# A change to a kernel

A Trainium2 kernel in raw Bass. Each change is traced through the code before it is run; then its result is given, and at the end why.

## The inputs

From the reference program:

~~~python
D_MODEL = 1024
BATCH = 1
SEQ = 256
DEPTH = 1
CHUNK = 64
SG_BLOCK = 128
A_WIDTH = 1024
A_GROUPS = 8
A_GROUP_DIM = A_WIDTH // A_GROUPS
B_WIDTH = 1024
B_GROUPS = 8
CONV_WIDTH = 3
D_FF = 4 * D_MODEL
N_BRANCHES = 2
EPS = 1e-6
IN_COLS = 2 * A_WIDTH + 3 * B_WIDTH + N_BRANCHES * D_MODEL
DEPTH_2 = 2
Q_BLOCK = 128
ROPE_THETA = 500000.0
NORM_EPS = 1e-6
N_MIXERS = 2
DA_HEADS = 8
DA_HEAD_DIM = D_MODEL // (2 * DA_HEADS)
DA_ROT = DA_HEAD_DIM // 4
MLA_HEADS = 16
MLA_Q_RANK = 384
MLA_KV_RANK = 256
MLA_NOPE = 64
MLA_ROPE = 32
MLA_V = 64
FFN_HIDDEN = 2816
N_DA_LAYERS = (DEPTH_2 + N_MIXERS - 1) // N_MIXERS
N_MLA_LAYERS = DEPTH_2 // N_MIXERS
_drawn_inputs = setup_inputs
def setup_inputs(seed=0):
    out = dict(first_inputs(seed))
    for name, value in second_inputs(seed + 1).items():
        if name != "x":
            out[name + "_2"] = value
    return out
def setup_inputs(seed=0):
    import zlib
    import numpy as np
    out = dict(_drawn_inputs(seed))
    spreads = {}
    factors = {'b_gate': 8.0,
     'attn_norm_g_2': 5.714,
     'ffn_norm_g_2': 7.228,
     'da_lam_q1_2': 8.0,
     'da_lam_k1_2': 3.233,
     'da_lam_q2_2': 2.768,
     'da_subln_g_2': 7.923,
     'mla_q_norm_g_2': 25.026,
     'mla_kv_norm_g_2': 30.852,
     'ffn_conv_b_2': 6.789,
     'final_norm_g_2': 32.211}
    for name, (base, spread) in spreads.items():
        noise = np.random.default_rng([zlib.crc32(name.encode()), seed]).standard_normal(out[name].shape)
        drawn = base * np.exp(spread * noise) if base else spread * noise
        out[name] = __import__('jax').numpy.asarray(drawn.astype(out[name].dtype))
    for name, factor in factors.items():
        out[name] = (out[name] * factor).astype(out[name].dtype)
    return out
~~~

## The kernel

This version passes the check below. Parts that the changes do not touch are left out, as marked.

~~~python
from contextlib import ExitStack
import concourse.bass as bass
from concourse import mybir
import numpy as np
ALU = mybir.AluOpType
ACT = mybir.ActivationFunctionType
AX = mybir.AxisListType
F32 = mybir.dt.float32
F32R = mybir.dt.float32r
P = 128
SEQ = 256
TT = SEQ // P
D = 1024
KT = D // P
EPS = 1e-6
# ... lines 16 to 19 left out
FFN = 2816
FB = FFN // P
DA_HEADS, DA_DIM = 8, 64
DA_ROT = DA_DIM // 4
LAMBDA_INIT = 0.2
MLA_HEADS, NOPE, ROPE, MLA_V = 16, 64, 32, 64
Q_RANK, KV_RANK = 384, 256
HEAD = NOPE + ROPE
THETA = 500000.0
RING = 4
# ... lines 30 to 32 left out
PAIR = 2 * P
# ... lines 34 to 36 left out
COL = {}
_at = 0
for _name, _rows in VEC_ROWS:
    COL[_name] = _at
# ... lines 41 to 45 left out
VEC_COLS = VEC_AT[5]
def conv_col(layer, tap):
    return VEC_AT[1 + 2 * layer + tap // 2] + CONV_ROWS * (tap % 2)
N_V, N_MIX, N_GATE, N_OUT, N_FF = 0, 4, 20, 36, 40
FF_UNITS = D_FF // PAIR
N_DA = N_FF + 2 * FF_UNITS
N_WO = N_DA + 12
N_FFN0 = N_WO + 4
N_MLA = N_FFN0 + 2 * FB
N_UKV = N_MLA + 3
N_UQ = N_UKV + 2
N_WO2 = N_UQ + 8
N_FFN1 = N_WO2 + 4
# ... lines 59 to 70 stand in the diff
    return 2 * j + 3 if j < units - 2 else units + j
def chunk_words(n):
    n0 = gated_stage(n)
    if n0 is not None:
        return D if is_down(n - n0) else KT * PAIR
# ... lines 76 to 80 left out
def gated_stage(n):
    return next((n0 for n0 in (N_FFN0, N_FFN1) if n0 <= n < n0 + 2 * FB), None)
def raw_slot(n):
    n0 = gated_stage(n)
    return n % RAW if n0 is None else n % RAW + RAW * ((n - n0) % 4 // 2)
def loads(n):
    n0 = gated_stage(n)
# ... lines 88 to 94 left out
def constants():
    ident = np.eye(P, dtype=np.float32)
    rots, tables = [], []
    for rot, starts in ((DA_ROT, (0, DA_DIM)), (ROPE, (NOPE,))):
        half = rot // 2
# ... lines 100 to 111 left out
        rots.append(r)
        tables += [cos, sin]
# ... lines 114 to 121 stand in the diff
    def mark(self, ins):
        ins.then_inc(self.sem, 1)
        self.n += 1
        return self.base + self.n
    def wait(self, value):
        self.eng.wait_ge(self.sem, value)
# ... lines 128 to 135 left out
def build(nc, a, out):
    ctx = ExitStack()
    with ctx:
        def sb(name, shape, dt=F32, scope=ctx):
            return scope.enter_context(nc.sbuf_tensor(name, shape, dt))
        def sem(name):
            return ctx.enter_context(nc.semaphore(name))
        raw = sb("raw", [P, RAW, SLOT])
        whl = sb("whl", [P, RING, 2, SLOT], F32R)
        xT = sb("xT", [P, KT, SEQ])
        hT = sb("hT", [P, KT, 2, SEQ], F32R)
        hf = sb("hf", [P, KT, SEQ])
        lat = sb("lat", [P, 5, 2, SEQ], F32R)
        zT = lat[:, 0:4, :, :].rearrange("p (a b) h s -> p a b h s", a=2)
        const = sb("const", [P, CONST_COLS])
        ident = const[:, 0:P]
        rot_da, rot_mla = const[:, P:2 * P], const[:, 2 * P:3 * P]
        cos_da, sin_da, cos_mla, sin_mla = [const[:, 3 * P + SEQ * k:3 * P + SEQ * (k + 1)] for k in range(4)]
        ones = {w: sb(f"ones_{w}", [P, P]) for w in (D, Q_RANK, KV_RANK)}
        vcol = sb("vcol", [P, VEC_COLS])
        subln = sb("subln", [P, 1])
        ss = sb("ss", [P, 2, SEQ])
        std = sb("std", [P, 2, SEQ])
        rstd = sb("rstd", [P, 2, SEQ])
        t_act = sb("t_act", [P, 2, 2, SEQ])
        t_dve = sb("t_dve", [P, 2, 2, SEQ])
        conv_in = sb("conv_in", [P, 2, 2, SEQ + 2])
        conv_out = sb("conv_out", [P, 2, 2, SEQ])
# ... lines 164 to 171 stand in the diff
        base_m = ExitStack()
        mT = sb("mT", [P, KT, 2, SEQ], F32R, base_m)
        base_m.close()
        base_one = ExitStack()
        mixed = hf
        vtok = sb("vtok", [P, TT, D], F32, base_one)
# ... lines 178 to 200 left out
        sq_gain = v_sb[:].rearrange("p t (a s) -> p (t a) s", s=SEQ)
        otok = hf[:].rearrange("p a b -> p (a b)").rearrange("p (t d) -> p t d", t=TT)
        opair = hf[:].rearrange("p a b -> p (a b)").rearrange("p (t c b e) -> p t c b e", t=TT, c=4, b=2)
        bank = [ctx.enter_context(nc.psum_tensor(f"bank{i}", [P, 2, SEQ], F32)) for i in range(RING)]
        up = [ctx.enter_context(nc.psum_tensor(f"up{i}", [P, 2, SEQ], F32)) for i in range(2)]
        px = ctx.enter_context(nc.psum_tensor("px", [P, 2, SEQ], F32))
        py = ctx.enter_context(nc.psum_tensor("py", [P, 2, SEQ], F32))
# ... lines 208 to 210 left out
        chunk_used = sem("chunk_used")
        bank_free = [sem(f"bank_free{b}") for b in range(RING)]
        x_landed, ws_landed, vec_landed, const_landed, bsb_landed, lam_landed = [
            sem(s) for s in ("x_landed", "ws_landed", "vec_landed", "const_landed", "bsb_landed", "lam_landed")]
        x_turned, x_read = sem("x_turned"), sem("x_read")
        vec_turned, vec_read = sem("vec_turned"), sem("vec_read")
        ws_turned, ws_read = sem("ws_turned"), sem("ws_read")
        const_set = sem("const_set")
        lam_sum, lam_exp = sem("lam_sum"), sem("lam_exp")
        dve_step, act_step = sem("dve_step"), sem("act_step")
        sq_ready = sem("sq_ready")
# ... lines 222 to 227 stand in the diff
        a_f, a_hi, a_ready = sem("a_f"), sem("a_hi"), sem("a_ready")
        c_hi, c_ready = sem("c_hi"), sem("c_ready")
        m_f, m_hi, m_ready = sem("m_f"), sem("m_hi"), sem("m_ready")
        ffs = [{k: sem(f"{k}{l}") for k in ("up_read", "conv_b", "conv_g", "silu", "z_f", "z_hi", "z_ready", "sum_done",
                                     "x_done")}
               for l in range(3)]
        rot_done, rope_done = sem("rot_done"), sem("rope_done")
        score_done, neg_max, prob_ready, attn_ready = [
            sem(s) for s in ("score_done", "neg_max", "prob_ready", "attn_ready")]
        turn_done, turn_read, pv_done, o_ready = [sem(s) for s in ("turn_done", "turn_read", "pv_done", "o_ready")]
        osq_ready, ostd_ready, of_ready, o_turned, o_hi, om_ready = [
            sem(s) for s in ("osq_ready", "ostd_ready", "of_ready", "o_turned", "o_hi", "om_ready")]
        lat_sq, lat_mean, lat_std, lat_hi, lat_ready = [
            sem(s) for s in ("lat_sq", "lat_mean", "lat_std", "lat_hi", "lat_ready")]
        kpe_rot, kpe_ready, kpe_spread = sem("kpe_rot"), sem("kpe_ready"), sem("kpe_spread")
        kv_done, k_read, v_read, ov_read = sem("kv_done"), sem("k_read"), sem("v_read"), sem("ov_read")
        y_ready, y_turned, y_read, y_stored = sem("y_ready"), sem("y_turned"), sem("y_read"), sem("y_stored")
# ... lines 245 to 251 left out
            return bank[0:2] if h == DA_HEADS - 1 else up
        def column(name, k0):
# ... lines 254 to 259 stand in the diff
        @block.sync
        def _(sp):
# ... lines 262 to 269 left out
            def load(n, src, i=0):
                _, kts, cols = src.shape
                dst = landing(n)[:, 0:kts * cols].rearrange("p (t c) -> p t c", c=cols)
# ... lines 273 to 319 left out
            def load_ffn(n0, units, load_up, load_down):
                for j in range(3):
                    load_up(n0 + j, j)
                with sp.Fori(0, units // 2 - 2) as i:
                    load_down(n0 + 3, i * 2, i)
# ... lines 325 to 332 stand in the diff
                dst = landing(n).rearrange("p (t h c) -> p t h c", h=2, c=P)
                slot_free(n, i)
                for h in range(2):
                    sp.dma_start(dst[:, :, h, :], w[:, :, h, bass.ds(j * P, P)]).then_inc(landed[raw_slot(n)], 16)
# ... lines 337 to 363 left out
        def _(pe):
# ... lines 365 to 397 left out
            def project_tokens(n, src, first=None, half=None):
                b = take(n) if half in (None, 0) else bank[bank_of(n)]
                order = [(t, kt) for t in range(TT) for kt in range(KT) if half in (None, t)]
                if first is not None:
                    order.sort(key=lambda at: at[1])
                for t, kt in order:
                    if first is not None and t == 0:
                        first(kt)
                    last = tokens(b[:, t, :], n, weight(n, 0, PAIR, kt, 0, PAIR), weight(n, 1, PAIR, kt, 0, PAIR),
                                  hi_lo(src, kt), t, t == 0 and kt == 0, kt == KT - 1)
                if half in (None, 1):
# ... lines 409 to 416 stand in the diff
                    pe.wait_ge(sq_ready, sum(SQUARES[:k + 1]))
# ... lines 418 to 427 stand in the diff
                    last = nc.tensor.transpose(py[:, 1, t * P:(t + 1) * P], rstd[:, half, t * P:(t + 1) * P], ident)
                last.then_inc(r_turned, 1)
            pe.wait_ge(x_landed, 16)
            pe.wait_ge(const_landed, 16)
            for b in range(KT // 2):
# ... lines 433 to 487 left out
            def ffn(l, n0, units, kts, k):
                f = ffs[l]
                def up_unit(j, m, q, i=0, first=None):
                    n = n0 + m
                    pe.wait_ge(lo_ready, i * RING + (n + 1))
                    if not (isinstance(j, int) and j < 2):
                        pe.wait_ge(f["up_read"], j - 1)
                    order = [(b, kt) for b in range(2) for kt in range(KT)]
                    if first is not None:
                        order.sort(key=lambda at: at[1])
                    for b, kt in order:
                        if first is not None and b == 0:
                            first(kt)
                        last = columns(up[q][:, b, :], n, PAIR, kt, b * P, P, hi_lo(hT, kt),
                                       b == 0 and kt == 0, kt == KT - 1)
                    last.then_inc(chunk_used, 1)
                def down_unit(j, m, q, i=0):
                    n = n0 + m
                    pe.wait_ge(lo_ready, i * RING + (n + 1))
                    pe.wait_ge(f["z_ready"], j + 1)
                    begin = isinstance(j, int) and j == 0
# ... lines 509 to 516 stand in the diff
                    last.then_inc(chunk_used, 1)
                up_unit(0, 0, 0, first=h_tile(k))
                mean(k)
                up_unit(1, 1, 1)
                up_unit(2, 2, 0)
                down_unit(0, 3, 0)
                up_unit(3, 4, 1)
                down_unit(1, 5, 1)
                up_unit(4, 6, 0)
                with pe.Fori(1, units // 2 - 2) as i:
                    down_unit(i * 2, 3, 0, i)
# ... lines 528 to 535 stand in the diff
            ffn(0, N_FF, FF_UNITS, 2, FF)
            def rotate(r, rot, rows):
                n = rope_chunks[r]
                pe.wait_ge(bank_free[bank_of(n)], uses(n) + 1)
                if r > 0:
                    pe.wait_ge(rope_done, r)
                mm(bank[2][0:rows, :, :], rot[0:rows, 0:rows], t_dve[0:rows, r % 2, :, :],
                   start=True, stop=True).then_inc(rot_done, 1)
# ... lines 544 to 557 left out
            def scores(banks, q, k):
                for b, qc, kc in zip(banks, q, k):
                    dst = b[:].rearrange("p a b -> p (a b)")
# ... lines 561 to 589 left out
                last.then_inc(o_turned, 1)
            for j in range(5):
# ... lines 592 to 599 stand in the diff
                    da_scores(one)
                if j == 4:
                    da_scores(one + 1)
                if proj and j > 0:
# ... lines 604 to 630 stand in the diff
            da_outputs(2)
            da_outputs(3)
# ... lines 633 to 643 left out
            def latent_mean(half, w, tiles, ready):
                pe.wait_ge(lat_sq, ready)
                for tile in tiles:
                    last = mm(px[:, half, :], ones[w][:], tile, start=tile is tiles[0], stop=tile is tiles[-1])
                last.then_inc(lat_mean, 1)
# ... lines 649 to 652 left out
            for c in range(2):
                n = N_UKV + c
                pe.wait_ge(lo_ready, n + 1)
                for b in range(RING):
# ... lines 657 to 660 left out
                    for j in range(2):
                        for kt in range(2):
# ... lines 663 to 671 stand in the diff
                    turn_reciprocal(1)
                for t in range(TT):
                    if c == 0:
                        pe.wait_ge(ffs[1]["up_read"], FB)
                    else:
                        pe.wait_ge(v_read, t + 1)
                    for kt in range(2):
                        w_hi, w_lo = [whl[:, n % RING, part, kt * D:(kt + 1) * D].rearrange(
                            "p (h s e) -> p h s e", s=2, e=MLA_V)[:, :, 1, :] for part in range(2)]
                        last = tokens(up[t][:], n, w_hi, w_lo, hi_lo(lat, 3 + kt), t, kt == 0, kt == 1)
                    if t == 0:
# ... lines 683 to 688 stand in the diff
                    pe.wait_ge(prob_ready, DA_HEADS + h - 1)
                scores([up[h % 2]], [q_sb[0:HEAD, h, :]], [k_sb[0:HEAD, h, :]])
# ... lines 691 to 709 left out
            for c in range(12):
                n, s_one, w_one = N_UQ + c, 2 * (c - 2), 2 * (c - 3)
                proj, rot, sc, wt, ot = [lag <= c < 8 + lag for lag in range(5)]
# ... lines 713 to 745 left out
        def _(act):
            step = Steps(act, act_step)
            fn = nc.scalar.activation
            def split_hi(n, i=0):
                if isinstance(i, int):
                    n, i = n + i * RING, 0
                if n >= N_END:
                    return
                slot, w = n % RING, chunk_words(n)
                act.wait_ge(landed[raw_slot(n)], i * landed_per_pass(n) + landed_count(n))
                if not (isinstance(i, int) and n + i * RING < RING):
                    act.wait_ge(chunk_used, i * RING + (n - RING + 1))
                fn(whl[:, slot, 0, 0:w], landing(n)[:, 0:w], ACT.Copy).then_inc(hi_ready, 1)
            def squares(k, pair_ready):
                fn(eps[:, 1:2], eps[:, 0:1], ACT.Sqrt)
                for c in range(4):
# ... lines 762 to 774 stand in the diff
                    fn(hT[:, kt, 0, :], hf[:, kt, :], ACT.Copy).then_inc(h_hi, 1)
            def round_x(c, gain):
                for kt in (2 * c, 2 * c + 1):
# ... lines 778 to 786 stand in the diff
            act.wait_ge(const_set, 1)
            split_hi(0)
            squares(0, lambda c: act.wait_ge(x_read, c + 1))
# ... lines 790 to 795 stand in the diff
                n = N_V + c
                split_hi(n + LEAD)
                free_wait(n)
                fn(vtok[:, :, c * PAIR:(c + 1) * PAIR], bank[c][:], ACT.Gelu).then_inc(bank_free[c], 1)
# ... lines 800 to 802 left out
            for t in range(TT):
                if t > 0:
                    act.wait_ge(v_sq, t)
                fn(t_flat, vtok[:, t, :], ACT.Square, accum_out=vstat[:, 0, t:t + 1]).then_inc(v_sq, 1)
# ... lines 807 to 829 left out
            with act.Fori(0, 4) as i:
                for s in range(4):
                    n = N_GATE + s
                    split_hi(n + LEAD, i)
                    if s % 2 == 0:
                        free_wait(n, i)
                        for b in range(2):
                            ins = fn(t_act[:, s // 2, b, :], bank[s][:, b, :], ACT.Sigmoid,
                                     bias=vcol[:, bass.ds(i * 2 + (COL["b_gate"] + KT * (s // 2) + b), 1)])
                        ins.then_inc(bank_free[s], 1)
                act.wait_ge(m_f, i + 1)
                fn(mT[:, bass.ds(i * 2, 2), 0, :], t_dve[:, 0, :, :], ACT.Copy).then_inc(m_hi, 1)
            def square_stage(n0, gain):
                for c in range(4):
                    n = n0 + c
                    split_hi(n + LEAD)
                    act.wait_ge(bank_free[n % RING], uses(n) + 1)
                    round_x(c, gain)
                    square_x(c)
            def ffn(l, n0, units, k, gain=None):
                f = ffs[l]
# ... lines 851 to 857 stand in the diff
                    if l == 0:
# ... lines 859 to 884 stand in the diff
                with act.Fori(0, whole) as i:
                    unit(i * 2 + 3, 4, i)
                    unit(i * 2 + 4, 6, i)
# ... lines 888 to 896 stand in the diff
                else:
# ... lines 898 to 909 stand in the diff
                if h >= 2:
                    if g < DA_HEADS:
# ... lines 912 to 914 left out
                for c, b in enumerate(banks):
                    flat = b[:].rearrange("p a b -> p (a b)")
                    for t, cols in enumerate((slice(0, P), slice(P, 3 * P))):
                        k = 2 * c + t
                        ins = fn(prob[:, h % 2, c, cols], flat[:, cols], ACT.Exp, bias=stat[:, h % 4, k:k + 1],
# ... lines 920 to 948 left out
            for j in range(5):
# ... lines 950 to 952 left out
                if att:
                    free_wait(n - 1)
                    for t in range(TT):
                        ins = fn(v_sb[:, t, (j - 1) * PAIR:j * PAIR], bank[bank_of(n - 1)][:, t, :],
# ... lines 957 to 968 left out
                if proj:
                    split_hi(n + 1 + LEAD)
# ... lines 971 to 973 left out
                    take_turned(one)
                if j == 4:
# ... lines 976 to 981 stand in the diff
                    round_outputs(0)
# ... lines 983 to 1049 left out
        def _(dve):
            step = Steps(dve, dve_step)
            tt, ts, stt, copy = (nc.vector.tensor_tensor, nc.vector.tensor_scalar, nc.vector.scalar_tensor_tensor,
                                 nc.vector.tensor_copy)
            def split_lo(n, i=0):
                if isinstance(i, int):
                    n, i = n + i * RING, 0
                if n >= N_END:
                    return
                slot, w = n % RING, chunk_words(n)
                dve.wait_ge(hi_ready, i * RING + (n + 1))
                tt(whl[:, slot, 1, 0:w], landing(n)[:, 0:w], whl[:, slot, 0, 0:w].bitcast(F32),
                   ALU.subtract).then_inc(lo_ready, 1)
            def chunk_wait(n, i=0):
                dve.wait_ge(chunk_used, i * RING + (n + 1))
            def add_squares(k, c):
                dve.wait_ge(sq_ready, sum(SQUARES[:k]) + c + 1)
                ins = tt(ss[:], ss[:], sq[c - 1], ALU.add)
                if c == 1:
                    step.wait(step.mark(ins))
                else:
                    ins.then_inc(ss_ready, 1)
# ... lines 1072 to 1090 stand in the diff
            def gain(name, kt):
                c = COL[name] + kt
                return vcol[:, c:c + 1]
            def normalise(name):
                def lo(kt):
                    dve.wait_ge(h_hi, kt + 1)
                    tt(hT[:, kt, 1, :], hf[:, kt, :], hT[:, kt, 0, :].bitcast(F32), ALU.subtract).then_inc(h_ready, 1)
# ... lines 1098 to 1102 left out
                lo(KT - 1)
            def rest_x(k, c, gain):
                for kt in (2 * c, 2 * c + 1):
                    dve.wait_ge(h_hi, KT * k + kt + 1)
                    stt(hT[:, kt, 1, :], xT[:, kt, :], gain(kt), hT[:, kt, 0, :].bitcast(F32), ALU.mult,
# ... lines 1108 to 1114 stand in the diff
            nc.vector.memset(conv_in[:, :, :, 0:2], 0.0).then_inc(const_set, 1)
            for b in range(KT // 2):
                dve.wait_ge(x_turned, b + 1)
                copy(xT[:, 2 * b:2 * b + 2, :], bank[b][:]).then_inc(x_read, 1)
            dve.wait_ge(vec_turned, 1)
            vec = step.mark(copy(vcol[:], py[:].rearrange("p a b -> p (a b)")[:, 0:VEC_COLS]))
            split_lo(0)
            sum_squares(0)
            step.wait(vec)
# ... lines 1124 to 1129 stand in the diff
            for u in range(2):
                dve.wait_ge(ws_turned, u + 1)
# ... lines 1132 to 1135 left out
            for j in range(2):
                step.wait(step.mark(tt(lam_rows[:, 2 * j, :], lam_rows[:, 2 * j, :], lam_rows[:, 2 * j + 1, :], ALU.mult)))
                ins = nc.vector.tensor_reduce(lam[:, j:j + 1], lam_rows[:, 2 * j, :], AX.X, ALU.add)
# ... lines 1139 to 1202 left out
            with dve.Fori(0, 4) as i:
# ... lines 1204 to 1212 left out
                tt(t_dve[:, 0, :, :], conv_out[:, 0, :, :], conv_out[:, 1, :, :], ALU.add).then_inc(m_f, 1)
# ... lines 1214 to 1216 left out
            def square_stage(n0, k, gain):
                for c in range(4):
                    n = n0 + c
                    split_lo(n + LEAD)
                    chunk_wait(n)
# ... lines 1222 to 1233 stand in the diff
                    chunk_wait(n0 + m, i)
                    scale = over_blocks(rstd[:, 0, :])
                    if l == 0:
                        tt(t_act[:, q, :, :], up[q][:], scale, ALU.mult).then_inc(f["up_read"], 1)
                        dve.wait_ge(f["up_read"], j + 1)
                        stt(t_dve[:, q, :, :], t_act[:, q, :, :], 0.0, t_act[:, q, :, :], ALU.max,
                            ALU.mult).then_inc(f["z_f"], 1)
                        split(0)
                        split(1)
                        z_lo, z_f, z_hi = zT[:, q, :, 1, :], t_dve[:, q, :, :], zT[:, q, :, 0, :]
                    else:
                        def tap(t, b):
                            dst = conv_out[:, q, b, :]
                            return stt(dst, conv_in[:, q, b, t:SEQ + t],
                                       vcol[:, bass.ds(j + (conv_col(l - 1, t) + FB * b), 1)], dst, ALU.mult, ALU.add)
                        tt(conv_in[:, q, :, 2:], up[q][:], scale, ALU.mult).then_inc(f["up_read"], 1)
                        split(0)
                        dve.wait_ge(f["conv_b"], j + 1)
                        near = [step.mark(tap(1, b)) for b in range(2)]
                        step.wait(near[0])
                        tap(0, 0).then_inc(f["conv_g"], 1)
                        step.wait(near[1])
                        value = step.mark(tap(0, 1))
                        step.wait(value)
# ... lines 1258 to 1264 stand in the diff
                step.wait(step.mark(reciprocal_deviation(k)))
                unit(0, 0, ahead=(3,))
                unit(1, 1, ahead=(4,))
                unit(2, 2)
                passes = units // 2 - 2
                whole = passes if l == 0 else passes - 1
                with dve.Fori(0, whole) as i:
                    step.enter(i, 0 if l == 0 else 6)
                    unit(i * 2 + 3, 4, i)
                    unit(i * 2 + 4, 6, i)
                step.leave(whole)
# ... lines 1276 to 1284 stand in the diff
                    else:
                        if gain is None:
                            add_squares(FINAL, 1)
                        chunk_wait(n0 + 2 * units - 1)
                    tt(xT[:, 2 * c:2 * c + 2, :], xT[:, 2 * c:2 * c + 2, :], bank[c][:], ALU.add).then_inc(f["x_done"], 1)
                    if gain is not None and c > 0:
                        rest_x(k + 1, c - 1, gain)
                if gain is None:
                    add_squares(FINAL, 2)
# ... lines 1294 to 1314 stand in the diff
                tt(t_dve[0:rows, r % 2, :, :], bank[bank_of(n)][0:rows], over_blocks(scale[0:rows]),
                   ALU.mult).then_inc(bank_free[bank_of(n)], 1)
            def rope_finish(r, rows, cos, sin, dst):
# ... lines 1318 to 1328 left out
            def row_max(h, g, banks):
# ... lines 1330 to 1333 left out
                for c, b in enumerate(banks):
                    flat = b[:].rearrange("p a b -> p (a b)")
                    for t, cols in enumerate((slice(0, P), slice(P, 3 * P))):
                        k = 2 * c + t
                        ins = nc.vector.tensor_reduce(stat[:, h % 4, k:k + 1], flat[:, cols], AX.X, ALU.max,
# ... lines 1339 to 1370 left out
            for j in range(5):
                n, one, proj, att = N_DA + 3 * j, 2 * j - 2, j < 4, j >= 1
# ... lines 1373 to 1386 left out
                if proj:
                    split_lo(n + 1 + LEAD)
                    rope_finish(2 * j, P, cos_da, sin_da, q_sb[:, pair, :])
                if att and proj:
# ... lines 1391 to 1396 stand in the diff
                if att:
                    weights(one + 1)
                if proj:
                    split_lo(n + 2 + LEAD)
# ... lines 1401 to 1412 left out
            def latent_out(s):
# ... lines 1414 to 1416 left out
                if s == 0:
                    step.mark(tt(hf[:, 4, :], b[:, 0, :], rstd[:, 0, :], ALU.mult))
                    ins = tt(hf[0:HEAD, 5, :], b[0:HEAD, 1, :], rstd[0:HEAD, 0, :], ALU.mult)
# ... lines 1420 to 1442 left out
            nc.vector.reciprocal(rstd[:, 1, :], std[:, 1, :]).then_inc(r_ready, 1)
            latent_rest(2)
            dve.wait_ge(kpe_rot, 1)
            step.wait(step.mark(tt(hf[rows, 7, :], py[rows, 0, :], sin_mla[rows], ALU.mult)))
            tt(hf[rows, 6, :], hf[rows, 6, :], hf[rows, 7, :], ALU.add).then_inc(kpe_ready, 1)
            dve.wait_ge(r_ready, 2)
            for c in range(2):
                split_lo(N_UKV + c + LEAD)
                for b in range(RING):
                    dve.wait_ge(kv_done, 5 * c + b + 1)
# ... lines 1453 to 1459 stand in the diff
            def mla_head(h):
                q = h % 4
                dve.wait_ge(pv_done, DA_HEADS + h + 1)
                step.wait(step.mark(nc.vector.reciprocal(stat[:, q, 8:10], stat[:, q, 4:6])))
                for t in range(TT):
                    ins = ts(otok[:, t, h * MLA_V:(h + 1) * MLA_V], py[:, h % 2, t * MLA_V:(t + 1) * MLA_V],
                             stat[:, q, 8 + t:9 + t], None, ALU.mult)
                ins.then_inc(ov_read, 1)
            for c in range(12):
                proj, rot, sc, wt, ot = [lag <= c < 8 + lag for lag in range(5)]
# ... lines 1470 to 1505 left out
~~~

## The check

Each version is built for the chip and then run in the instruction-level simulator with its race detector on. The run must end, and the outputs must be finite and agree with the reference within bounds. A version can fail by a data race, a semaphore race, a deadlock, NaN or inf, wrong values, a read of memory that it has not written, or a refusal by the build. The simulator fills memory that was never written with NaN and refuses most reads of bytes that still belong to an earlier tile.

## Change 1, to the kernel above

~~~diff
--- before.py
+++ after.py
@@ -59,12 +59,14 @@
 N_END = N_FFN1 + 2 * FB
 PLAIN = [n for n in range(N_END) if n < N_FF or N_DA <= n < N_FFN0 or N_MLA <= n < N_UKV or N_UQ <= n < N_FFN1]
 def bank_of(n):
+    if n == N_DA + 2:
+        return 3
     return n % 2 if N_DA <= n < N_WO or N_UQ <= n < N_WO2 else n % RING
 def uses(n, bank=None):
     bank = bank_of(n) if bank is None else bank
     return sum(1 for m in PLAIN if m < n and bank_of(m) == bank)
 def is_down(m):
-    return m == 2 * FB - 2 or (m >= 3 and m % 2 == 1)
+    return m in (2 * FB - 4, 2 * FB - 2) or (m >= 3 and m % 2 == 1 and m != 2 * FB - 5)
 def up_chunk(j):
     return j if j < 3 else 2 * j - 2
 def down_chunk(j, units):
@@ -114,8 +116,8 @@
     return np.ascontiguousarray(np.concatenate([ident] + rots + tables, axis=1))
 CONST_COLS = 3 * P + 4 * SEQ
 MIX, FF, QKV, FFN0, MLA, FFN1, FINAL = range(7)
-SQUARES = [4, 4, 8, 4, 4, 4, 4]
-DEVIATIONS = [1, 1, 2, 1, 1, 1, 1]
+SQUARES = [4, 4, 5, 4, 4, 4, 4]
+SUMS = [1, 1, 2, 1, 1, 1, 1]
 class Steps:
     def __init__(self, eng, sem):
         self.eng, self.sem, self.start, self.base, self.n = eng, sem, 0, 0, 0
@@ -164,8 +166,8 @@
         sq = [conv_out[:, 0], conv_out[:, 1], t_dve[:, 0]]
         vstat = sb("vstat", [P, 3, TT])
         lam = sb("lam", [P, 8])
-        eps = sb("eps", [P, 3])
-        ones_eps = sb("ones_eps", [P, P])
+        eps = sb("eps", [P, 4])
+        final_g = sb("final_g", [P, 2 * KT])
         both_g = sb("both_g", [P, KT])
         scaled = sb("scaled", [P, SEQ])
         r_tok = sb("r_tok", [P, 2 * TT])
@@ -222,6 +224,7 @@
         x_ready = sem("x_ready")
         ss_ready, mean_ready, std_ready = sem("ss_ready"), sem("mean_ready"), sem("std_ready")
         hf_ready, h_hi, h_ready = sem("hf_ready"), sem("h_hi"), sem("h_ready")
+        final_g_ready = sem("final_g_ready")
         r_ready, r_turned, r_read = sem("r_ready"), sem("r_turned"), sem("r_read")
         v_sq, v_std, v_norm = sem("v_sq"), sem("v_std"), sem("v_norm")
         mix_done, mix_read = sem("mix_done"), sem("mix_read")
@@ -254,6 +257,8 @@
             return lambda kt: vcol[:, COL[name] + k0 + kt:COL[name] + k0 + kt + 1]
         def latent_gain(k):
             return column("mla_q_norm_g_2", 0)(k) if k < 3 else column("mla_kv_norm_g_2", -3)(k)
+        def late_z(l, j, units):
+            return int(l > 0 and isinstance(j, int) and j >= units - 2)
         def landing(n):
             s = raw_slot(n)
             return raw[:, s, :] if s < RAW else raw_more[:, s - RAW, :]
@@ -325,8 +330,12 @@
                     load_up(n0 + 4, i * 2 + 3, i)
                     load_down(n0 + 5, i * 2 + 1, i)
                     load_up(n0 + 6, i * 2 + 4, i)
-                load_down(n0 + 2 * units - 5, units - 4)
-                load_up(n0 + 2 * units - 4, units - 1)
+                if gated_stage(n0) is None:
+                    load_down(n0 + 2 * units - 5, units - 4)
+                    load_up(n0 + 2 * units - 4, units - 1)
+                else:
+                    load_up(n0 + 2 * units - 5, units - 1)
+                    load_down(n0 + 2 * units - 4, units - 4)
                 for j in range(units - 3, units):
                     load_down(n0 + down_chunk(j, units), j)
             def load_gated_up(w, n, j, i=0):
@@ -409,8 +418,8 @@
                     last.then_inc(chunk_used, 1)
             def h_tile(k):
                 return lambda kt: pe.wait_ge(h_ready, KT * k + kt + 1)
-            def mean(k):
-                pe.wait_ge(ss_ready, k + 1)
+            def mean(k, half=0):
+                pe.wait_ge(ss_ready, sum(SUMS[:k]) + half + 1)
                 if k in (MIX, FINAL):
                     mm(px[:, 0, :], ones[D][:], ss[:, 0, :], start=True, stop=False)
                     mm(px[:, 0, :], ones[D][:], ss[:, 1, :], start=False, stop=False)
@@ -418,10 +427,7 @@
                     mm(px[:, 0, :], ones[D][:], sq[2][:, 0, :], start=False, stop=False)
                     last = mm(px[:, 0, :], ones[D][:], sq[2][:, 1, :], start=False, stop=True)
                 else:
-                    last = mm(px[:, 0, :], ones[D][:], ss[:, 0, :], start=True, stop=True)
-                if k == QKV:
-                    mm(px[:, 1, :], ones[D][:], ss[:, 1, :], start=True, stop=False)
-                    last = mm(px[:, 1, :], ones_eps[:], ss[:, 0, :], start=False, stop=True)
+                    last = mm(px[:, half, :], ones[D][:], ss[:, half, :], start=True, stop=True)
                 last.then_inc(mean_ready, 1)
             def turn_reciprocal(half):
                 for t in range(TT):
@@ -509,8 +515,9 @@
                     end = isinstance(j, int) and j == units - 1
                     for blk in range(KT):
                         for kt in range(kts):
+                            z = zT[:, q, kt + late_z(l, j, units), :, :]
                             last = columns(bank[blk // 2][:, blk % 2, :], n, D, kt, blk * P, P,
-                                           (zT[:, q, kt, 0, :], zT[:, q, kt, 1, :]),
+                                           (z[:, 0, :], z[:, 1, :]),
                                            begin and kt == 0 and blk % 2 == 0, end and kt == kts - 1)
                         if end and blk % 2 == 1 and blk < KT - 1:
                             last.then_inc(f["sum_done"], 1)
@@ -528,8 +535,12 @@
                     up_unit(i * 2 + 3, 4, 1, i)
                     down_unit(i * 2 + 1, 5, 1, i)
                     up_unit(i * 2 + 4, 6, 0, i)
-                down_unit(units - 4, 2 * units - 5, 0)
-                up_unit(units - 1, 2 * units - 4, 1)
+                if l == 0:
+                    down_unit(units - 4, 2 * units - 5, 0)
+                    up_unit(units - 1, 2 * units - 4, 1)
+                else:
+                    up_unit(units - 1, 2 * units - 5, 1)
+                    down_unit(units - 4, 2 * units - 4, 0)
                 for j in range(units - 3, units):
                     down_unit(j, down_chunk(j, units), j % 2)
             project_square(N_OUT, mT, m_pair)
@@ -592,8 +603,6 @@
                 n, one, proj, att = N_DA + 3 * j, 2 * j - 2, j < 4, j >= 1
                 if proj:
                     project(n, hT, first=h_tile(QKV) if j == 0 else None, half=None if j == 0 else 0)
-                if j == 0:
-                    mean(QKV)
                 if j >= 2:
                     da_weigh(one - 1)
                 if att:
@@ -604,27 +613,35 @@
                     project(n, hT, half=1)
                 if proj:
                     project(n + 1, hT, half=0)
+                if j == 0:
+                    mean(QKV, 0)
                 if att:
                     da_turn(one)
                 if att and proj:
                     da_scores(one + 1)
                 if proj:
                     project(n + 1, hT, half=1)
+                if j > 0 and proj:
                     rotate(2 * j, rot_da, P)
                 if j == 4:
                     da_outputs(1)
                 if att:
                     da_weigh(one)
+                if proj:
+                    project_tokens(n + 2, hT, half=0)
                 if j == 0:
+                    rotate(0, rot_da, P)
                     pe.wait_ge(r_ready, 1)
                     turn_reciprocal(0)
-                if proj:
-                    project_tokens(n + 2, hT, half=0)
+                elif proj:
                     rotate(2 * j + 1, rot_da, P)
                 if j == 3:
                     da_outputs(0)
                 if proj:
                     project_tokens(n + 2, hT, half=1)
+                if j == 0:
+                    rotate(1, rot_da, P)
+                    mean(QKV, 1)
                 if att:
                     da_turn(one + 1)
             da_weigh(DA_HEADS - 1)
@@ -663,9 +680,6 @@
                             last = columns(bank[b][0:HEAD, j, :], n, D, kt, (2 * b + j) * P, HEAD,
                                            hi_lo(lat, 3 + kt), j == 0 and kt == 0, kt == 1)
                     last.then_inc(kv_done, 1)
-                    if c == 0 and b == 1:
-                        pe.wait_ge(lat_std, 1)
-                        latent_mean(0, Q_RANK, (sq[1][:, 0, :], sq[2][:, 0, :], sq[2][:, 1, :]), 3)
                 if c == 0:
                     pe.wait_ge(r_ready, 2)
                     pe.wait_ge(kpe_ready, 1)
@@ -683,6 +697,9 @@
                         last.then_inc(kv_done, 1)
                     else:
                         last.then_inc(chunk_used, 1)
+                if c == 0:
+                    pe.wait_ge(lat_std, 1)
+                    latent_mean(0, Q_RANK, (sq[1][:, 0, :], sq[2][:, 0, :], sq[2][:, 1, :]), 3)
             def mla_scores(h):
                 pe.wait_ge(rope_done, 8 + h // 2 + 1)
                 if h >= 2:
@@ -762,13 +779,13 @@
                     pair_ready(c)
                     fn(ss[:] if c == 0 else sq[c - 1], xT[:, 2 * c:2 * c + 2, :],
                        ACT.Square).then_inc(sq_ready, 1)
-            def deviation(k):
-                if k not in (MIX, FINAL):
+            def deviation(k, half=0):
+                if k not in (MIX, FINAL) and half == 0:
                     fn(eps[:, 1:2], eps[:, 0:1], ACT.Sqrt)
-                act.wait_ge(mean_ready, k + 1)
-                if k == QKV:
-                    fn(std[:, 1, :], px[:, 1, :], ACT.Sqrt, bias=eps[:, 2:3]).then_inc(std_ready, 1)
-                fn(std[:, 0, :], px[:, 0, :], ACT.Sqrt, bias=eps[:, 0:1]).then_inc(std_ready, 1)
+                act.wait_ge(mean_ready, sum(SUMS[:k]) + half + 1)
+                both = k == QKV and half == 0
+                fn(std[:, half, :], px[:, half, :], ACT.Sqrt,
+                   bias=eps[:, 2:3] if both else eps[:, 0:1]).then_inc(std_ready, 1)
             def round_h():
                 for kt in range(KT):
                     act.wait_ge(hf_ready, kt + 1)
@@ -778,9 +795,9 @@
                     fn(hT[:, kt, 0, :], xT[:, kt, :], ACT.Identity, scale=gain(kt)).then_inc(h_hi, 1)
             def square_x(c):
                 fn(hf[:, 2 * c:2 * c + 2, :], xT[:, 2 * c:2 * c + 2, :], ACT.Square).then_inc(sq_ready, 1)
-            def square_x_gain(c):
-                for kt in (2 * c, 2 * c + 1):
-                    ins = fn(sq_gain[:, kt, :], xT[:, kt, :], ACT.Square, scale=column("norm_final_g", 0)(kt))
+            def square_x_gain():
+                for kt in range(KT // 2, KT):
+                    ins = fn(sq_gain[:, kt, :], xT[:, kt, :], ACT.Square, scale=final_g[:, KT + kt:KT + kt + 1])
                 ins.then_inc(sq_ready, 1)
             def free_wait(n, i=0):
                 act.wait_ge(chunk_used, i * RING + (n + 1))
@@ -790,6 +807,8 @@
             deviation(0)
             split_hi(1)
             round_h()
+            act.wait_ge(final_g_ready, 1)
+            fn(final_g[:, KT:2 * KT], final_g[:, 0:KT], ACT.Sqrt)
             act.wait_ge(lam_sum, 1)
             fn(lam[:, 2:4], lam[:, 0:2], ACT.Exp).then_inc(lam_exp, 1)
             for c in range(4):
@@ -851,7 +870,8 @@
                 conv = lambda tap, b, j: vcol[:, bass.ds(j + (conv_col(l - 1, tap) + FB * b), 1)]
                 def unit(j, m, i=0, ahead=None):
                     q = j % 2 if isinstance(j, int) else (m // 2 + 1) % 2
-                    ahead = (m + 3, m + 4) if ahead is None else ahead
+                    if ahead is None:
+                        ahead = (m + 3, m + 4) if l == 0 else (m + 4, m + 5)
                     def split(k):
                         if k < len(ahead):
                             split_hi(n0 + ahead[k], i)
@@ -859,26 +879,34 @@
                         split(0)
                         split(1)
                     else:
+                        last = isinstance(j, int) and j == units - 1
                         act.wait_ge(f["up_read"], j + 1)
                         for b in range(2):
                             ins = fn(conv_out[:, q, b, :], conv_in[:, q, b, 2:], ACT.Identity, bias=conv(3, b, j),
                                      scale=conv(2, b, j))
                         ins.then_inc(f["conv_b"], 1)
-                        split(0)
+                        if not last:
+                            split(0)
                         act.wait_ge(f["conv_g"], j + 1)
                         fn(t_act[:, q, 0, :], conv_out[:, q, 0, :], ACT.Silu).then_inc(f["silu"], 1)
-                        split(1)
                     act.wait_ge(f["z_f"], j + 1)
-                    if m > 1:
+                    late = late_z(l, j, units)
+                    if m > 1 and not late:
                         act.wait_ge(chunk_used, i * RING + (n0 + m + 2))
                     if l == 0:
                         fn(zT[:, q, :, 0, :], t_dve[:, q, :, :], ACT.Copy).then_inc(f["z_hi"], 1)
                     else:
-                        fn(zT[:, q, 0, 0, :], t_dve[:, q, 0, :], ACT.Copy).then_inc(f["z_hi"], 1)
+                        fn(zT[:, q, late, 0, :], t_dve[:, q, 0, :], ACT.Copy).then_inc(f["z_hi"], 1)
+                        if last:
+                            split(0)
+                        split(1)
                 split_hi(n0 + 2)
                 deviation(k)
-                unit(0, 0, ahead=(3,))
-                unit(1, 1, ahead=(4,))
+                if l > 0:
+                    split_hi(n0 + 3)
+                    fn(eps[:, 3:4], eps[:, 0:1], ACT.Silu)
+                unit(0, 0, ahead=(3,) if l == 0 else (4,))
+                unit(1, 1, ahead=(4,) if l == 0 else (5,))
                 unit(2, 2)
                 passes = units // 2 - 2
                 whole = passes if l == 0 else passes - 1
@@ -888,9 +916,11 @@
                 if whole < passes:
                     unit(whole * 2 + 3, 4, whole)
                     unit(whole * 2 + 4, 6, whole)
-                m = 2 * units - 4
-                unit(units - 1, m)
-                split_hi(n0 + m + 5)
+                if l == 0:
+                    unit(units - 1, 2 * units - 4)
+                    split_hi(n0 + 2 * units + 1)
+                else:
+                    unit(units - 1, 2 * units - 5, ahead=(2 * units, 2 * units + 1))
                 if gain is None:
                     squares(FINAL, lambda c: act.wait_ge(f["x_done"], c + 1))
                     deviation(FINAL)
@@ -898,12 +928,13 @@
                     for c in range(4):
                         act.wait_ge(f["x_done"], c + 1)
                         round_x(c, gain)
-                    for c in range(4):
-                        square_x(c)
+                        if k + 1 != QKV:
+                            square_x(c)
             square_stage(N_OUT, column("norm_ff_g", 0))
             ffn(0, N_FF, FF_UNITS, FF, lambda kt: both_g[:, kt:kt + 1])
+            square_x_gain()
             for c in range(4):
-                square_x_gain(c)
+                square_x(c)
             pxf = px[:].rearrange("p a b -> p (a b)")
             def exponentials(h, g, banks):
                 act.wait_ge(neg_max, g + 1)
@@ -976,6 +1007,8 @@
                     round_outputs(1)
                 if att and proj:
                     exponentials(one + 1, one + 1, score_banks(one + 1))
+                if j == 0:
+                    deviation(QKV, 1)
                 if proj:
                     split_hi(n + 2 + LEAD)
                 if j == 3:
@@ -1072,19 +1105,26 @@
             def sum_squares(k):
                 for c in (1, 2):
                     add_squares(k, c)
-            def sum_tree(k, tiles, dst):
+            def sum_tree(tiles, dst):
                 step.wait(step.mark(tt(tiles[:, 0:4, :], tiles[:, 0:4, :], tiles[:, 4:8, :], ALU.add)))
                 step.wait(step.mark(tt(tiles[:, 0:2, :], tiles[:, 0:2, :], tiles[:, 2:4, :], ALU.add)))
                 return tt(dst, tiles[:, 0, :], tiles[:, 1, :], ALU.add)
-            def sum_x(k):
-                dve.wait_ge(sq_ready, sum(SQUARES[:k]) + 4)
-                ins = sum_tree(k, hf[:], ss[:, 0, :])
-                if k == QKV:
-                    dve.wait_ge(sq_ready, sum(SQUARES[:k]) + 8)
-                    ins = sum_tree(k, sq_gain, ss[:, 1, :])
-                ins.then_inc(ss_ready, 1)
+            def sum_x(k, half=0):
+                dve.wait_ge(sq_ready, sum(SQUARES[:k + 1]))
+                sum_tree(hf[:], ss[:, half, :]).then_inc(ss_ready, 1)
+            def sum_x_gain():
+                for kt in range(KT // 2):
+                    last = step.mark(stt(sq_gain[:, kt, :], xT[:, kt, :], final_g[:, kt:kt + 1], xT[:, kt, :],
+                                         ALU.mult, ALU.mult))
+                step.wait(last)
+                dve.wait_ge(sq_ready, sum(SQUARES[:QKV]) + 1)
+                sum_tree(sq_gain, ss[:, 0, :]).then_inc(ss_ready, 1)
+            def add_pair(k, c):
+                dve.wait_ge(sq_ready, sum(SQUARES[:k]) + c + 1)
+                a = hf[:, 0:2, :] if c == 1 else ss[:]
+                step.wait(step.mark(tt(ss[:], a, hf[:, 2 * c:2 * c + 2, :], ALU.add)))
             def reciprocal_deviation(k, half=0):
-                dve.wait_ge(std_ready, sum(DEVIATIONS[:k + 1]))
+                dve.wait_ge(std_ready, sum(SUMS[:k]) + half + 1)
                 return nc.vector.reciprocal(rstd[:, half, :], std[:, half, :])
             def over_blocks(row):
                 return row.unsqueeze(1).broadcast_to([row.shape[0], 2, SEQ])
@@ -1108,7 +1148,6 @@
                         ALU.subtract).then_inc(h_ready, 1)
             nc.vector.memset(eps[:, 0:2], EPS)
             nc.vector.memset(eps[:, 2:3], EPS * EPS)
-            nc.vector.memset(ones_eps[:], EPS / D)
             for w in (D, Q_RANK, KV_RANK):
                 nc.vector.memset(ones[w][:], 1.0 / w)
             nc.vector.memset(wsT[CHUNK:P, :, 0:CHUNK], 0.0)
@@ -1124,6 +1163,9 @@
             ts(subln[:], gain("da_subln_g_2", 0), 1.0 - LAMBDA_INIT, None, ALU.mult)
             tt(both_g[:], vcol[:, COL["norm_final_g"]:COL["norm_final_g"] + KT],
                vcol[:, COL["attn_norm_g_2"]:COL["attn_norm_g_2"] + KT], ALU.mult)
+            of_final = slice(COL["norm_final_g"], COL["norm_final_g"] + KT)
+            step.wait(step.mark(tt(final_g[:, 0:KT], vcol[:, of_final], vcol[:, of_final], ALU.mult)))
+            ts(final_g[:, 0:KT], final_g[:, 0:KT], EPS, None, ALU.add).then_inc(final_g_ready, 1)
             step.wait(step.mark(reciprocal_deviation(MIX)))
             normalise("norm_mix_g")
             split_lo(1)
@@ -1222,12 +1264,15 @@
                     tt(xT[:, 2 * c:2 * c + 2, :], xT[:, 2 * c:2 * c + 2, :], bank[n % RING][:],
                        ALU.add).then_inc(bank_free[n % RING], 1)
                     rest_x(k, c, gain)
-                sum_x(k)
+                    if c > 0:
+                        add_pair(k, c)
+                tt(ss[:, 0, :], ss[:, 0, :], ss[:, 1, :], ALU.add).then_inc(ss_ready, 1)
             def ffn(l, n0, units, k, gain=None):
                 f = ffs[l]
                 def unit(j, m, i=0, ahead=None):
                     q = j % 2 if isinstance(j, int) else (m // 2 + 1) % 2
                     ahead = (m + 3, m + 4) if ahead is None else ahead
+                    late = late_z(l, j, units)
                     def split(k):
                         if k < len(ahead):
                             split_lo(n0 + ahead[k], i)
@@ -1258,7 +1303,7 @@
                         dve.wait_ge(f["silu"], j + 1)
                         tt(t_dve[:, q, 0, :], t_act[:, q, 0, :], conv_out[:, q, 1, :], ALU.mult).then_inc(f["z_f"], 1)
                         split(1)
-                        z_lo, z_f, z_hi = zT[:, q, 0, 1, :], t_dve[:, q, 0, :], zT[:, q, 0, 0, :]
+                        z_lo, z_f, z_hi = zT[:, q, late, 1, :], t_dve[:, q, 0, :], zT[:, q, late, 0, :]
                     dve.wait_ge(f["z_hi"], j + 1)
                     tt(z_lo, z_f, z_hi.bitcast(F32), ALU.subtract).then_inc(f["z_ready"], 1)
                 split_lo(n0 + 2)
@@ -1276,9 +1321,13 @@
                 if whole < passes:
                     unit(whole * 2 + 3, 4, whole)
                     unit(whole * 2 + 4, 6, whole)
-                m = 2 * units - 4
-                unit(units - 1, m)
-                split_lo(n0 + m + 5)
+                if l == 0:
+                    unit(units - 1, 2 * units - 4)
+                    split_lo(n0 + 2 * units + 1)
+                else:
+                    unit(units - 1, 2 * units - 5, ahead=(2 * units - 1,))
+                    split_lo(n0 + 2 * units)
+                    split_lo(n0 + 2 * units + 1)
                 for c in range(4):
                     if c < 3:
                         dve.wait_ge(f["sum_done"], c + 1)
@@ -1294,21 +1343,20 @@
                     step.wait(step.mark(reciprocal_deviation(FINAL)))
                 else:
                     rest_x(k + 1, 3, gain)
-                    sum_x(k + 1)
+                    if k + 1 == QKV:
+                        sum_x_gain()
+                    else:
+                        sum_x(k + 1)
             square_stage(N_OUT, FF, column("norm_ff_g", 0))
             ffn(0, N_FF, FF_UNITS, FF, lambda kt: both_g[:, kt:kt + 1])
             def take_deviation():
-                dve.wait_ge(std_ready, sum(DEVIATIONS[:QKV]) + 1)
-                nc.vector.reciprocal(rstd[:, 0, :], std[:, 1, :]).then_inc(r_ready, 1)
+                reciprocal_deviation(QKV).then_inc(r_ready, 1)
                 dve.wait_ge(r_ready, 1)
                 step.wait(step.mark(ts(scaled[:], rstd[:, 0, :], DA_SCALE, None, ALU.mult)))
             def normalise_x():
-                step.wait(step.mark(reciprocal_both()))
+                step.wait(step.mark(reciprocal_deviation(QKV, 1)))
                 for kt in range(KT):
                     stt(xT[:, kt, :], xT[:, kt, :], gain("norm_final_g", kt), rstd[:, 1, :], ALU.mult, ALU.mult)
-            def reciprocal_both():
-                dve.wait_ge(std_ready, sum(DEVIATIONS[:QKV + 1]))
-                return nc.vector.reciprocal(rstd[:, 1, :], std[:, 0, :])
             def rope_start(r, rows, scale):
                 n = rope_chunks[r]
                 chunk_wait(n)
@@ -1391,6 +1439,8 @@
                     row_max(one + 1, one + 1, score_banks(one + 1))
                 if proj:
                     rope_start(2 * j + 1, P, rstd[:, 0, :])
+                if j == 0:
+                    sum_x(QKV, 1)
                 if j == 3:
                     norm_outputs(0)
                     norm_outputs(1)
@@ -1453,7 +1503,7 @@
                     h = 8 * c + 2 * b
                     tt(k_sb[0:NOPE, h:h + 2, :], bank[b][0:NOPE], over_blocks(rstd[0:NOPE, 1, :]),
                        ALU.mult).then_inc(k_read, 1)
-                    if c == 0 and b == RING - 1:
+                    if c == 1 and b == 0:
                         dve.wait_ge(lat_std, 2)
                         step.wait(step.mark(nc.vector.reciprocal(rstd[:, 0, :], std[:, 0, :])))
                         step.wait(step.mark(ts(scaled[:], rstd[:, 0, :], MLA_SCALE, None, ALU.mult)))
~~~

### Trace

1. The diff, hunk by hunk.
- `bank_of(N_DA + 2)` becomes 3; `is_down` makes chunk 39 an up and 40 a down.
- `SQUARES`/`SUMS` recount `sq_ready`, `ss_ready`, `mean_ready`, `std_ready`.
- `eps` grows to 4 columns; `final_g` [P,16] is new, `ones_eps` is gone, `final_g_ready` is added.
- `late_z` picks a z slot. SP, PE, ACT and DVE swap the tails of the gated FFNs.
- `mean`/`deviation` take a half. The QKV means move in the PE's j=0 body, and the rotates with them.
- The Q latent mean moves behind the V projection.
- ACT: gain squares, Silu preload, `ahead` of (m+4, m+5), late `split(1)`.
- DVE: `sum_x_gain`, `add_pair`, `sum_x(QKV, 1)`.

2. Algebra of the QKV norm. Two norms in a row give x·g/sqrt(mean(x²(g²+eps)) + eps²). `final_g[:, 0:KT]` is g²+EPS, and ACT takes its root for `Square`. The bias is `eps[:, 2:3]`, set to EPS·EPS. The DVE covers kt 0..3 and ACT covers 4..7. The formula is kept.

3. `final_g` writers: tt, `step.wait`, then ts with `final_g_ready`. ACT waits for 1 before its `Sqrt` into columns 8..15. Later DVE `step.wait`s cover the ts before `sum_x_gain`. Both halves are written before their reads.

4. `sq_ready` counts: MIX 4, FF 4, QKV 1+4, FFN0 4, MLA 4. `sum_x_gain` waits for 8+1=9, which the single increment of `square_x_gain` meets; `sum_x(QKV, 1)` waits for 13. `add_pair(k, c)` for FF waits for 6, 7 and 8 with c=1..3, and each sum is step-waited before the next. The counts agree.

5. Is there a cycle in DA j=0? PE: chunks N_DA and N_DA+1, `mean(QKV, 0)`, tokens half 0, `rotate(0)`, turn, tokens half 1, `rotate(1)`, `mean(QKV, 1)`. The DVE issues `rope_start(1)` and then `sum_x(QKV, 1)`, neither of which needs the second mean. ACT's `deviation(QKV, 1)` follows the split of n+1+LEAD, so PE already has chunk N_DA+2. Where `normalise_x` is called lies in left-out lines. The printed lines show no cycle.

6. Bank 3 for N_DA+2=74: the earlier reader is the DVE residual add of FFN 0 at c=3. `project(N_DA)` waits for `h_tile(QKV)` up to tile 7, which `rest_x(k + 1, 3, gain)` gives after that add. That closes bank 3 on the printed lines; `uses` follows `bank_of`.

7. Gated FFN chunk map, units=22. Downs: 3,5..37, 40, 41, 42, 43, which is 22. Ups: 0,1,2,4..38, 39, also 22. SP's loop has passes i=0..8 and ends at 6+32=38; then up 39, down 40 and downs 41..43. PE takes 39 and 40 in the same order. The map is consistent between SP and PE.

8. Does ACT split each chunk once and at its right shape? Statically: `n0+2`, `n0+3`, unit 0 gives 4, unit 1 gives 5, unit 2 with m=2 gives 6 and 7. In the Fori, m=4 gives 8+4i and 9+4i, and m=6 gives 10+4i and 11+4i. `passes` = 9 and `whole` = 8, so i runs 0..7. First trip: 8, 9, 10, 11. Middle, i=4: 24..27. Last, i=7: 36, 37, 38, 39. The peeled pass i=8 gives 40..43, and the last unit gives 44 and 45. Each occurs once, but chunk 39 falls inside the symbolic loop.

9. What shape does the loop give chunk 39? `split_hi` folds i into n only when `isinstance(i, int)`. Here n stays n0+11, so `w = chunk_words(n)` uses `is_down(11)`, which is true: w = D = 1024. Chunk 39 is an up of `KT * PAIR` = 2048 words. Columns 1024..2047 of its hi part are not rewritten.

10. Does another line rewrite them? The DVE's `ahead` stays (m+3, m+4), so its loop ends at 10+28=38 and chunk 39 is split in the peeled pass with w=2048. There `tt` subtracts `whl[:, slot, 0, 0:w]`, whose upper half is left from an older, wide chunk. So lo becomes raw minus stale hi: finite, written memory, but no longer a small remainder. PE reads this pair for up unit 21.

11. The landing wait has the same flaw. `act.wait_ge(landed[raw_slot(n)], i * landed_per_pass(n) + landed_count(n))` uses n0+11's per-pass amount, that of a down. `load_gated_up` sends two DMAs for chunk 39, h=0 and h=1, each `.then_inc(landed[raw_slot(n)], 16)`. The bodies of `loads` and `load_down` are partly left out; with one DMA per down, the value waited for is 16 short of the 32 that chunk 39 adds. The destination is viewed as `"p (t h c)"`, so even the first 1024 columns hold pieces of both DMAs.

12. Is the second DMA ordered with the readers by anything else? The DVE waits only for `hi_ready` and then reads all 2048 columns of `landing(n)`. ACT's `chunk_used` wait concerns the old `whl` slot. The Trainium skill's DMA page says that two DMAs in flight sharing one semaphore can fill each other's count, and that queue order is not completion order. So the write of h=1 is unordered with the ACT Copy and the DVE subtract.

13. Other FFN places. The peeled pass i=8 is static, so 40 and 42 are downs of 1024 words and 43 is right too. `late_z` puts units 20 and 21 into the second z slot, and PE, ACT and DVE pick the same one. ACT's delayed `split(1)` stands after its z copy, while the DVE's split stands before its `z_hi` wait: `z_f` precedes it and ACT reaches the copy first. No cycle.

14. MLA: PE issues `latent_mean(0, ...)` after the c=0 tokens. The DVE waits for `lat_std` 2 only after its c=1, b=0 read. PE's c=0 tokens wait for `up_read`, not for that reciprocal. No cycle is seen on the printed lines.

15. Weighing. The forecast rests on chunk 39 in the eighth ACT loop pass of the first gated FFN. The short landing wait leaves a DMA write racing with reads on every schedule as far as ordering goes, and it is met before the degraded weights could show as wrong values. The intermediate count might instead be reported as a semaphore race, a near second. Wrong values come third, if downs happened to carry two DMAs. A data race is expected.

Verdict before the run: it fails with a data race (chance of passing: 7 in 100).

### Result

The version failed with a semaphore race.

~~~text
SemaphoreRace: Activation (I-6380) waits for semaphore $103 landed3 >= 160, which can be met by SP (I-340) (incremented it to 160) and also by SP (I-341) (incremented it to 176): on hardware the wait may pass after either.
~~~

## Trying a fix

Step 11 holds, with steps 8 and 9. On landed3, Activation waits for 160, the count after SP (I-340); SP (I-341) makes it 176. Chunk 39 needs both increments, so its split must be static. Peeling one more ACT pass supplies that in both gated FFNs.

~~~diff
--- before.py
+++ after.py
@@ -910,11 +910,11 @@
                 unit(2, 2)
                 passes = units // 2 - 2
-                whole = passes if l == 0 else passes - 1
+                whole = passes if l == 0 else passes - 2
                 with act.Fori(0, whole) as i:
                     unit(i * 2 + 3, 4, i)
                     unit(i * 2 + 4, 6, i)
-                if whole < passes:
-                    unit(whole * 2 + 3, 4, whole)
-                    unit(whole * 2 + 4, 6, whole)
+                for i in range(whole, passes):
+                    unit(i * 2 + 3, 4, i)
+                    unit(i * 2 + 4, 6, i)
                 if l == 0:
                     unit(units - 1, 2 * units - 4)
~~~

The ACT loop now ends with chunks 34 and 35. The static passes 7 and 8 split 36 to 43, and chunk 39 takes its own landing total and all 2048 words. Each chunk is still split once and in order. No tile or semaphore is added. The main risk is a second fault in the rearranged MLA mean or the second gated FFN, which the first message may have hidden; passing is more likely than not. Chance of passing: 78 in 100.

The patched version passed the check.

The run confirms that peeling pass 7 clears the reported race and that this check finds no further fault behind it; the patched version was not run on a chip. The lines that compute the landing totals are left out; that the first trip's chunk gives 16 too few rests on the message's counts of 160 and 176. The patch cures the fault: chunk 39 gets its own landing total and width. It gives up one looped ACT pass, now written out in both gated FFNs, and no overlap or part of the change. The DVE loop ends at chunk 38 and needs no mend.

## Why change 1 failed

The deciding rule comes from `split_hi`: only an integer i is folded into n, so a symbolic trip takes its landing total and its width from the first trip's chunk. Before the change ACT's `ahead` of (m+3, m+4) ended the loop at chunk 38, and chunk 42, then the only irregular one, fell into the static pass.

A chip would be harmed. The Trainium skill's DMA page says that issuing two DMAs on one queue does not order their landing, and the wait does not count both, so ACT may copy columns of a half that has not landed. The high words 1024 to 2047 would be stale in any case (not run).

The trace in hindsight. Steps 8 to 11 reached the cause. Step 15 went wrong: it ranked "a DMA write racing with reads" first and called a semaphore race "a near second". Step 5 also lists `mean(QKV, 0)` after the whole of chunk N_DA+1, while the code puts it between that chunk's two halves; nothing turns on this.

The assumption left untested was that the checker would speak at the reads. The wait `act.wait_ge(landed[raw_slot(n)], ...)` is issued before the Copy that reads `landing(n)`. Step 11 had already found its value 16 short, with two increments of 16 on that one semaphore. A wait that different increments can meet should have been ranked ahead of the data race that follows from it.

The second fault of steps 9 and 10, the width of 1024 for a 2048-word chunk, is absent from the patched version, because its static pass takes the width from n0+39.

To carry over. When a change makes one chunk irregular, list which symbolic loop trip reaches it on each engine, since the start and the step per trip of the wait values, and the widths, come there from the first trip's chunk. Where a wait is one increment short on a shared semaphore, and the increment left out is of the same size, has landed too (as the message shows here with 160 and 176) and is ordered neither after the wait nor after the increments it counts, expect this checker to report the wait before the reads behind it.
